# A change to a kernel

A Trainium2 kernel in Tile for eight cores. Each change is traced through the code before it is run; then its result is given, and at the end why.

## The inputs

From the reference program:

~~~python
D_MODEL = 1024
BATCH = 1
SEQ = 512
DEPTH = 2
N_EVEN = (DEPTH + 1) // 2
N_ODD = DEPTH // 2
ROPE_THETA = 10000.0
NORM_EPS = 1e-6
Q_BLOCK = 128
HG_W = D_MODEL // 2
HGRN_HEAD_DIM = 128
HGRN_HEADS = HG_W // HGRN_HEAD_DIM
HGRN_CHUNK = 64
MLA_NOPE_DIM = 128
MLA_ROPE_DIM = 64
MLA_V_DIM = 128
MLA_HEADS = (D_MODEL - HG_W) // MLA_V_DIM
MLA_Q_LORA = 3 * D_MODEL // 8
MLA_KV_LORA = D_MODEL // 4
MLA_QK_DIM = MLA_NOPE_DIM + MLA_ROPE_DIM
MLA_SCALE = MLA_QK_DIM ** -0.5
AB_SIZES = (HG_W,) * 5 + (MLA_Q_LORA, MLA_KV_LORA, MLA_ROPE_DIM)
AB_IN = sum(AB_SIZES)
AB_SPLITS = tuple(int(s) for s in np.cumsum(AB_SIZES)[:-1])
AB_MIX = HG_W + MLA_HEADS * MLA_V_DIM
DIFF_HEAD_DIM = 64
DIFF_HEADS = D_MODEL // (2 * DIFF_HEAD_DIM)
DIFF_SCALE = DIFF_HEAD_DIM ** -0.5
C_IN = 3 * D_MODEL
FFN_HIDDEN = ((8 * D_MODEL + 3 * 256 - 1) // (3 * 256)) * 256
kernel_name = 'hgrn2_mla_diffattn_hybrid_encoder'
F32 = jnp.float32
_drawn_inputs = setup_float32
def setup_float32(seed: int = 0) -> dict:
    key = jax.random.key(0)
    ks = jax.random.split(key, 22)
    def w(i, shape, fan_in):
        return jax.random.normal(ks[i], shape, F32) * (fan_in ** -0.5)
    def gain(i, shape):
        return 1.0 + 0.02 * jax.random.normal(ks[i], shape, F32)
    return {
        'x': jax.random.normal(ks[0], (BATCH, SEQ, D_MODEL), F32),
        'norm_attn': gain(1, (DEPTH, D_MODEL)),
        'norm_ffn': gain(2, (DEPTH, D_MODEL)),
        'ffn_w_gate': w(3, (DEPTH, D_MODEL, FFN_HIDDEN), D_MODEL),
        'ffn_w_up': w(4, (DEPTH, D_MODEL, FFN_HIDDEN), D_MODEL),
        'ffn_w_down': w(5, (DEPTH, FFN_HIDDEN, D_MODEL), FFN_HIDDEN),
        'ab_w_in': w(6, (N_EVEN, D_MODEL, AB_IN), D_MODEL),
        'hgrn_lower_bound': 0.5 * jax.random.normal(ks[7], (2, N_EVEN + 1, HG_W), F32),
        'hgrn_out_norm': gain(8, (N_EVEN, HG_W)),
        'mla_q_norm': gain(9, (N_EVEN, MLA_Q_LORA)),
        'mla_w_uq': w(10, (N_EVEN, MLA_Q_LORA, MLA_HEADS * MLA_QK_DIM), MLA_Q_LORA),
        'mla_kv_norm': gain(11, (N_EVEN, MLA_KV_LORA)),
        'mla_w_ukv': w(12, (N_EVEN, MLA_KV_LORA, MLA_HEADS * (MLA_NOPE_DIM + MLA_V_DIM)), MLA_KV_LORA),
        'ab_w_out': w(13, (N_EVEN, AB_MIX, D_MODEL), AB_MIX),
        'c_w_in': w(14, (N_ODD, D_MODEL, C_IN), D_MODEL),
        'diff_lambda_q1': 0.1 * jax.random.normal(ks[15], (N_ODD, DIFF_HEAD_DIM), F32),
        'diff_lambda_k1': 0.1 * jax.random.normal(ks[16], (N_ODD, DIFF_HEAD_DIM), F32),
        'diff_lambda_q2': 0.1 * jax.random.normal(ks[17], (N_ODD, DIFF_HEAD_DIM), F32),
        'diff_lambda_k2': 0.1 * jax.random.normal(ks[18], (N_ODD, DIFF_HEAD_DIM), F32),
        'diff_out_norm': gain(19, (N_ODD, 2 * DIFF_HEAD_DIM)),
        'c_w_out': w(20, (N_ODD, D_MODEL, D_MODEL), D_MODEL),
        'final_norm': gain(21, (D_MODEL,)),
    }
def setup_float32(seed=0):
    import zlib
    import numpy as np
    out = dict(_drawn_inputs(seed))
    spreads = {}
    factors = {'hgrn_out_norm': 34.011,
     'mla_q_norm': 8.0,
     'mla_kv_norm': 8.0,
     'diff_lambda_k2': 3.996,
     'diff_out_norm': 31.93,
     'final_norm': 7.573,
     'norm_ffn': 8.0}
    for name, (base, spread) in spreads.items():
        noise = np.random.default_rng([zlib.crc32(name.encode()), seed]).standard_normal(out[name].shape)
        drawn = base * np.exp(spread * noise) if base else spread * noise
        out[name] = __import__('jax').numpy.asarray(drawn.astype(out[name].dtype))
    for name, factor in factors.items():
        out[name] = (out[name] * factor).astype(out[name].dtype)
    return out
def setup_inputs():
    return {k: jnp.asarray(v).astype(jnp.bfloat16) for k, v in setup_float32(0).items()}
~~~

## The kernel

This version passes the check below. Parts that the changes do not touch are left out, as marked.

~~~python
import math
from contextlib import ExitStack
import ml_dtypes
import numpy as np
import concourse.bass as bass
from concourse import mybir
BF = mybir.dt.bfloat16
F32 = mybir.dt.float32
R32 = mybir.dt.float32r
U16 = mybir.dt.uint16
AF = mybir.ActivationFunctionType
ALU = mybir.AluOpType
AX = mybir.AxisListType
RG = [list(range(8))]
EPS = 1e-6
ALL = ("core_a", "core_b", "hbm")
def input_shard_spec():
    return {
        "ffn_w_gate": (None, None, ALL),
        "ffn_w_up": (None, None, ALL),
        "ffn_w_down": (None, ALL, None),
    }
def _tables():
# ... lines 24 to 31 left out
    feat_cs = np.stack([np.concatenate([fc, fc]), np.concatenate([fs, fs])], 1).astype(np.float32)
    rot = np.zeros((128, 128), np.float32)
    for b in (0, 64):
        for d in range(32):
            rot[b + 32 + d, b + d] = -1.0
            rot[b + d, b + 32 + d] = 1.0
    f = np.concatenate([fc, fs])
    mla_cs = np.stack([f, f[:, ::-1]]).astype(np.float32)
    mask = np.triu(np.ones((128, 128))).astype(np.uint16)
    return perm, mla_cs, feat_cs, rot.astype(bf), mask
def kernel(tc, ins, outs):
    nc = tc.nc
# ... lines 44 to 53 left out
    V, A, G, T, SY = nc.vector, nc.scalar, nc.gpsimd, nc.tensor, nc.sync
    with ExitStack() as es:
        wp = es.enter_context(tc.sbuf_pool(name="w", bufs=1))
        kp = es.enter_context(tc.sbuf_pool(name="keep", bufs=1))
        rp = es.enter_context(tc.sbuf_pool(name="r", bufs=2))
        ps = es.enter_context(tc.psum_pool(name="ps", bufs=4))
        ps2 = es.enter_context(tc.psum_pool(name="ps2", bufs=2))
        m0 = es.enter_context(ExitStack())
        ap = m0.enter_context(tc.sbuf_pool(name="m0", bufs=1))
        def pb(shape, dt=F32):
            return ps.tile(shape, dt, name="bank", tag="bank")
        def pd(shape, dt=F32):
            return ps2.tile(shape, dt, name="dbank", tag="dbank")
        xa = ap.tile([128, 4, 1024], BF, name="xa", tag="xa")
        for i in range(4):
            SY.dma_start(out=xa[:, i, :], in_=ins["x"][0][bass.ds(dr * (384 - 256 * i) + 128 * i, 128), :])
        rows = wp.tile([52, 128], BF, name="rows")
        rows0 = wp.tile([8, 128], BF, name="rows0")
        ident = wp.tile([128, 128], BF, name="ident")
        A.dma_start(out=ident[:], in_=perm_d[0])
        A.dma_start(out=rows0[:], in_=ins["norm_attn"][0].rearrange("(k p) -> k p", p=128))
        perm = wp.tile([128, 128], BF, name="perm")
        SY.dma_start(out=perm[:], in_=perm_d[bass.ds(dr, 1)].rearrange("o p f -> (o p) f"))
        rowsl = wp.tile([2, 128], BF, name="rowsl")
        SY.dma_start(
            out=rowsl[:], in_=ins["hgrn_lower_bound"][bass.ds(dr, 1), :, bass.ds(hd * 128, 128)].rearrange("o l p -> (o l) p")
        )
        wab = ins["ab_w_in"][0]
        wqfi = wp.tile([128, 3, 8, 128], BF, name="wqfi", tag="wqkv")
        wq, wf, wi = wqfi[:, 0], wqfi[:, 1], wqfi[:, 2]
        def load_unit(w, col):
            SY.dma_start(out=w, in_=wab[:, bass.ds(col, 128)].rearrange("(k p) n -> p k n", p=128))
        wown = wp.tile([128, 8, 1216], BF, name="wown", tag="wbig")
        wv_own = wab[:, 2048:3264].rearrange("(k p) n -> p k n", p=128)
        load_unit(wf, hd * 128 + dr * 512 + 512)
        SY.dma_start(out=wown[:, :, 896:1216], in_=wv_own[:, :, 896:1216])
        SY.dma_start(out=rows[0:16, :], in_=ins["norm_attn"][:].rearrange("l (k p) -> (l k) p", p=128))
        SY.dma_start(out=rows[16:32, :], in_=ins["norm_ffn"][:].rearrange("l (k p) -> (l k) p", p=128))
        SY.dma_start(out=rows[32:36, :], in_=ins["hgrn_out_norm"][0].rearrange("(k p) -> k p", p=128))
        SY.dma_start(out=rows[36:39, :], in_=ins["mla_q_norm"][0].rearrange("(k p) -> k p", p=128))
        SY.dma_start(out=rows[39:41, :], in_=ins["mla_kv_norm"][0].rearrange("(k p) -> k p", p=128))
        SY.dma_start(out=rows[41:44, :], in_=ins["diff_out_norm"][:].to_broadcast([3, 128]))
        SY.dma_start(out=rows[44:52, :], in_=ins["final_norm"][:].rearrange("(k p) -> k p", p=128))
        load_unit(wq, hd * 128)
        SY.dma_start(out=wown[:, :, 512:896], in_=wv_own[:, :, 512:896])
        wukv = wp.tile([128, 2, 256], BF, name="wukv")
        SY.dma_start(out=wukv[:], in_=ins["mla_w_ukv"][0][:, bass.ds(hd * 256, 256)].rearrange("(k p) n -> p k n", p=128))
        wuq = wp.tile([128, 3, 192], BF, name="wuq")
        SY.dma_start(out=wuq[:], in_=ins["mla_w_uq"][0][:, bass.ds(hd * 192, 192)].rearrange("(k p) n -> p k n", p=128))
        mcs = ap.tile([128, 512], F32, name="mcs")
        SY.dma_start(out=mcs[:], in_=mlacs_d[bass.ds(dr, 1)].rearrange("o p f -> (o p) f"))
        load_unit(wi, hd * 128 + 1536)
        lamr = wp.tile([128, 4, 64], BF, name="lamr")
        for j, n in enumerate(("diff_lambda_q1", "diff_lambda_k1", "diff_lambda_q2", "diff_lambda_k2")):
            SY.dma_start(out=lamr[:, j, :], in_=ins[n][0:1, :].to_broadcast([128, 64]))
        mask = wp.tile([128, 128], U16, name="mask")
        SY.dma_start(out=mask[:], in_=mask_d[:])
        xm = ap.tile([64, 1024], BF, name="xm")
        SY.dma_start(out=xm[:], in_=ins["x"][0][bass.ds(pid * 64, 64), :])
        SY.dma_start(out=wown[:, :, 0:512], in_=wv_own[:, :, 0:512])
        wout = [wp.tile([128, 8, 1024], BF, name="wout0"), None]
        wg, wu, wd = [], [], []
        def ffn_tiles(pool, l):
            wg.append(pool.tile([128, 8, 352], BF, name=f"wg{l}"))
            wu.append(pool.tile([128, 8, 352], BF, name=f"wu{l}"))
            wd.append(pool.tile([128, 3, 1024], BF, name=f"wd{l}"))
        ffn_tiles(wp, 0)
        def load_ffn(l, mm=None):
            for d in (
                SY.dma_start(out=wg[l][:], in_=ins["ffn_w_gate"][l].rearrange("(k p) n -> p k n", p=128)),
                SY.dma_start(out=wu[l][:], in_=ins["ffn_w_up"][l].rearrange("(k p) n -> p k n", p=128)),
                SY.dma_start(out=wd[l][:, 0:2, :], in_=ins["ffn_w_down"][l][0:256].rearrange("(k p) n -> p k n", p=128)),
                SY.dma_start(out=wd[l][0:96, 2, :], in_=ins["ffn_w_down"][l][256:352]),
            ):
                if mm is not None:
                    after(d, mm)
        SY.dma_start(out=wout[0][:], in_=ins["ab_w_out"][0].rearrange("(k p) n -> p k n", p=128))
        load_ffn(0)
        ones = wp.tile([128, 128], BF, name="ones")
        V.memset(ones[:], 1.0)
        wz = wp.tile([128, 512], BF, name="wz")
        G.memset(wz[:], 0.0)
        def warm(n, src=None):
            wb = pb([128, 512])
            for _ in range(n):
                T.matmul(wb[:], lhsT=ones[:], rhs=wz[:] if src is None else src, start=True, stop=True)
        ones32 = wp.tile([128, 128], F32, name="ones32")
        V.memset(ones32[:], 1.0)
        onesr = wp.tile([128, 128], R32, name="onesr")
        V.tensor_copy(out=onesr[:], in_=ones[:])
        ones15 = wp.tile([128, 128], BF, name="ones15")
        V.memset(ones15[:], 1.5)
        epst = wp.tile([128, 1], F32, name="epst")
        V.memset(epst[:], EPS)
        warm(12)
        def rstd_from_sum(dst, src, n):
            p = dst.shape[0]
            A.activation(out=dst, in_=src, func=AF.Ln, scale=1.0 / n, bias=epst[0:p, :])
            return A.activation(out=dst, in_=dst, func=AF.Exp, scale=-0.5)
        def table(name, after=None):
            ld = A.preload_act_table_set(name)
            if after is not None:
                tc.add_manual_dep(
                    ld.ins, after.ins.name, mybir.DependencyInfo(mybir.DependencyClass.NoSync, mybir.DependencyReason.DATA), reason="table order"
                )
            return ld
        table("natural_log_exp_and_others")
        gcol0 = wp.tile([128, 8], F32, name="gcol0")
        gps0 = pb([128, 8], BF)
        T.transpose(out=gps0[:], in_=rows0[:], identity=ident[0:8, 0:8])
        V.tensor_copy(out=gcol0[:], in_=gps0[:])
        ssa = ap.tile([128, 4], F32, name="ssa")
        for i in range(4):
            junk = rp.tile([128, 1024], BF, name="junk")
            A.activation(out=junk[:], in_=xa[:, i, :], func=AF.Square, accum_out=ssa[:, i : i + 1])
        ra = ap.tile([128, 4], F32, name="ra")
        rstd_from_sum(ra[:], ssa[:], 1024)
        hT = ap.tile([128, 8, 512], BF, name="hT")
# ... lines 172 to 185 left out
        dg = ap.tile([128, 4, 128], R32, name="dg", tag="dg")
        for i in range(4):
            V.tensor_scalar(out=dg[:, i, :], in0=perm[:], scalar1=ra[:, i : i + 1], scalar2=None, op0=ALU.mult)
        ve = ap.tile([128, 4], F32, name="ve")
        V.tensor_scalar(out=ve[:], in0=ssa[:], scalar1=256.0 * EPS / 1024, scalar2=256.0 * EPS * EPS, op0=ALU.mult, op1=ALU.add)
        dv = ap.tile([128, 4, 128], BF, name="dv")
        for i in range(4):
            G.tensor_scalar(out=dv[:, i, :], in0=perm[:], scalar1=ve[:, i : i + 1], scalar2=None, op0=ALU.mult)
        lcol = wp.tile([128, 2], F32, name="lcol")
        gpsl = pb([128, 2], BF)
        T.transpose(out=gpsl[:], in_=rowsl[:], identity=ident[0:2, 0:2])
        V.tensor_copy(out=lcol[:], in_=gpsl[:])
        lbt = wp.tile([128, 4], F32, name="lbt")
        V.tensor_sub(out=lbt[:, 0:1], in0=lcol[:, 1:2], in1=lcol[:, 0:1])
        V.tensor_scalar(out=lbt[:, 0:1], in0=lbt[:, 0:1], scalar1=80.0, scalar2=None, op0=ALU.min)
        A.activation(out=lbt[:, 1:2], in_=lbt[:, 0:1], func=AF.Exp)
        A.activation(out=lbt[:, 1:2], in_=lbt[:, 1:2], func=AF.Ln, bias=ones32[:, 0:1])
        A.activation(out=lbt[:, 2:3], in_=lbt[:, 1:2], func=AF.Exp, scale=-1.0)
        lbc = wp.tile([128, 2], F32, name="lbc")
        V.tensor_scalar(out=lbc[:, 0:1], in0=lbt[:, 2:3], scalar1=4.54e-5, scalar2=None, op0=ALU.max)
        V.tensor_sub(out=lbt[:, 3:4], in0=lbt[:, 0:1], in1=lbt[:, 1:2])
        V.tensor_scalar(out=lbc[:, 1:2], in0=lbt[:, 3:4], scalar1=math.log(128.0**-0.5), scalar2=None, op0=ALU.add)
# ... lines 208 to 213 left out
        rbc = ap.tile([128, 512], F32, name="rbc")
        A.copy(out=rbc[:], in_=rps[:])
        mr = ap.tile([128, 512], F32, name="mr", tag="dg")
        G.tensor_tensor(out=mr[:], in0=mcs[:], in1=rbc[:], op=ALU.mult)
        wkr = ap.tile([128, 8, 128], BF, name="wkr")
        G.tensor_copy(out=wkr[:, :, 0:64], in_=wown[:, :, 1152:1216])
        G.tensor_scalar(out=wkr[:, :, 64:96], in0=wown[:, :, 1184:1216], scalar1=-1.0, scalar2=None, op0=ALU.mult)
        G.tensor_copy(out=wkr[:, :, 96:128], in_=wown[:, :, 1152:1184])
        wuq32 = ap.tile([128, 3, 256], R32, name="wuq32")
        wukv32 = ap.tile([128, 2, 256], R32, name="wukv32")
        G.tensor_copy(out=wukv32[:], in_=wukv[:])
        G.tensor_copy(out=wuq32[:, :, 0:192], in_=wuq[:])
        G.tensor_scalar(out=wuq32[:, :, 192:224], in0=wuq[:, :, 160:192], scalar1=-1.0, scalar2=None, op0=ALU.mult)
        G.tensor_copy(out=wuq32[:, :, 224:256], in_=wuq[:, :, 128:160])
        fr = ap.tile([128, 512], F32, name="fr")
        V.tensor_tensor(out=fr[:], in0=fps[:], in1=rbc[:], op=ALU.mult)
        V.tensor_scalar(out=fr[:], in0=fr[:], scalar1=-80.0, scalar2=None, op0=ALU.max)
        fe = ap.tile([128, 512], F32, name="fe")
        A.activation(out=fe[:], in_=fr[:], func=AF.Exp, scale=-1.0)
        fB = ap.tile([128, 512], F32, name="fB")
        A.activation(out=fB[:], in_=fe[:], func=AF.Ln, bias=ones32[:, 0:1])
        fA = fe
        fA_ins = A.activation(out=fA[:], in_=fe[:], func=AF.Ln, scale=lbc[:, 0:1], bias=ones32[:, 0:1])
        cum = ap.tile([128, 512], F32, name="cum")
        V.tensor_tensor_scan(out=cum[:], data0=fA[:], data1=fB[:], initial=0.0, op0=ALU.add, op1=ALU.subtract)
        V.tensor_tensor(out=fr[:], in0=fr[:], in1=fB[:], op=ALU.add)
        kE = fr
        A.activation(out=kE[:], in_=fr[:], func=AF.Exp, scale=-1.0, bias=lbc[:, 1:2])
        kb = ap.tile([128, 512], BF, name="kb")
        G.tensor_tensor(out=kb[:], in0=kE[:], in1=rbc[:], op=ALU.mult)
        def silu(dst, x_, name):
            sh = [128, x_.shape[-1]]
            xc = ap.tile(sh, F32, name=name + "c")
            V.tensor_scalar(out=xc[:], in0=x_, scalar1=-80.0, scalar2=None, op0=ALU.max)
            A.activation(out=xc[:], in_=xc[:], func=AF.Exp, scale=-1.0)
            A.activation(out=xc[:], in_=xc[:], func=AF.Ln, bias=ones32[:, 0:1])
            A.activation(out=xc[:], in_=xc[:], func=AF.Exp, scale=-1.0)
            V.tensor_tensor(out=dst, in0=x_, in1=xc[:], op=ALU.mult)
        gcol = wp.tile([128, 52], F32, name="gcol")
        gps = pb([128, 52], BF)
        T.transpose(out=gps[:], in_=rows[:], identity=ident[0:52, 0:52])
        V.tensor_copy(out=gcol[:], in_=gps[:])
        def gain(base, n):
            return gcol[:, base : base + n]
# ... lines 258 to 261 left out
        def latent(src, nt, cols, n, gbase, name):
            sq_ = rp.tile([128, 1024], BF, name="junk")
# ... lines 264 to 272 left out
            t_ = ap.tile([128, cols], F32, name=name + "t")
            A.activation(out=t_[:], in_=sp_[:], func=AF.Ln, scale=1.0 / n)
            A.activation(out=t_[:], in_=t_[:], func=AF.Exp, scale=-0.5)
            c_ = ap.tile([128, nt, cols], R32, name=name)
# ... lines 277 to 283 left out
        ncr = ap.tile([128, 3], F32, name="ncr")
        V.tensor_scalar(out=ncr[:], in0=cum[:, 127:384:128], scalar1=-1.0, scalar2=None, op0=ALU.mult)
        for b in (256, 128, 64, 32, 16):
            nb = 256 // b
            E = rp.tile([128, 512], BF, name="E", tag="t1k", bufs=8)
# ... lines 289 to 294 left out
            else:
                D = rp.tile([128, 512], F32, name="D", tag="t2k", bufs=4)
# ... lines 297 to 304 left out
        D = rp.tile([128, 512], F32, name="D", tag="t2k", bufs=4)
        c3 = cum[:].rearrange("p (n b) -> p n b", b=16)
        d3 = D[:].rearrange("p (n b) -> p n b", b=16)
        V.tensor_tensor(out=d3, in0=c3, in1=c3[:, :, 7:8].to_broadcast([128, 32, 16]), op=ALU.subtract)
        Eq = rp.tile([128, 512], BF, name="Eq", tag="t1k", bufs=8)
        Ek = rp.tile([128, 512], BF, name="Ek", tag="t1k", bufs=8)
        A.activation(out=Eq[:], in_=D[:], func=AF.Exp)
        A.activation(out=Ek[:], in_=D[:], func=AF.Exp, scale=-1.0)
# ... lines 313 to 315 left out
        qs = ap.tile([128, 512], F32, name="qs")
        V.tensor_tensor(out=qs[:], in0=qps[:], in1=rbc[:], op=ALU.mult)
        qb = ap.tile([128, 512], BF, name="qb")
# ... lines 319 to 322 left out
        big = ap.tile([128, 4, 512], R32, name="big", tag="xa")
        kr = big[0:64, 0:3, :]
        kn = big[:, 3, :]
        V.tensor_tensor(out=kr[:, 0, :], in0=krp[0:64, :], in1=mr[0:64, :], op=ALU.mult)
        V.tensor_tensor(out=kr[:, 1, :], in0=krp[64:128, :], in1=mr[64:128, :], op=ALU.mult)
        G.tensor_tensor(out=kr[:, 2, :], in0=kr[:, 0, :], in1=kr[:, 1, :], op=ALU.add)
# ... lines 329 to 337 left out
        vb = ap.tile([128, 4, 128], BF, name="vb")
        A.copy(out=vb[:], in_=vps[:])
        lev = {}
        for b in (256, 128, 64, 32, 16):
            E = Es[b]
            L = ap.tile([128, 512], BF, name=f"L{b}")
# ... lines 344 to 350 left out
        q0 = ap.tile([128, 512], BF, name="q0")
        k0 = ap.tile([128, 512], BF, name="k0")
        V.tensor_tensor(out=q0[:], in0=Eq[:], in1=qb[:], op=ALU.mult)
        V.tensor_tensor(out=k0[:], in0=Ek[:], in1=kb[:], op=ALU.mult)
        li = 0.8 - 0.6 * math.exp(-0.3)
        lam = wp.tile([128, 4], F32, name="lam")
        lp = wp.tile([128, 2, 64], F32, name="lp")
        V.tensor_tensor(out=lp[:, 0, :], in0=lamr[:, 0, :], in1=lamr[:, 1, :], op=ALU.mult)
        V.tensor_tensor(out=lp[:, 1, :], in0=lamr[:, 2, :], in1=lamr[:, 3, :], op=ALU.mult)
        V.tensor_reduce(out=lam[:, 0:2], in_=lp[:], axis=AX.X, op=ALU.add)
        A.activation(out=lam[:, 0:2], in_=lam[:, 0:2], func=AF.Exp)
        V.tensor_sub(out=lam[:, 2:3], in0=lam[:, 1:2], in1=lam[:, 0:1])
        V.tensor_scalar(out=lam[:, 3:4], in0=lam[:, 2:3], scalar1=-li, scalar2=None, op0=ALU.add)
        dgain = wp.tile([128, 1], F32, name="dgain")
        V.tensor_scalar(out=dgain[:], in0=gcol[:, 41:42], scalar1=1.0 - li, scalar2=None, op0=ALU.mult)
# ... lines 366 to 368 left out
        xT = kp.tile([128, 8, 64], F32, name="xT", tag="res", bufs=2)
        A.copy(out=xT[:], in_=tx[:])
        def norm_stats(x_):
            s_ = rp.tile([128, 8, 64], BF, name="nsq", tag="t1k", bufs=8)
            A.activation(out=s_[:], in_=x_[:], func=AF.Square)
            sp_ = pb([128, 64])
            for k in range(8):
                T.matmul(sp_[:], lhsT=ones[:], rhs=s_[:, k, :], start=(k == 0), stop=(k == 7))
            r_ = rp.tile([128, 64], F32, name="nr")
            return r_, rstd_from_sum(r_[:], sp_[:], 1024)
        rm, _ = norm_stats(xT)
        hmT = ap.tile([128, 8, 64], BF, name="hmT")
        xg = rp.tile([128, 8, 64], F32, name="nxg", tag="t2k", bufs=4)
        V.tensor_tensor(out=xg[:], in0=xT[:], in1=gain(0, 8).unsqueeze(2).to_broadcast([128, 8, 64]), op=ALU.mult)
        V.tensor_tensor(out=hmT[:], in0=xg[:], in1=rm[:].unsqueeze(1).to_broadcast([128, 8, 64]), op=ALU.mult)
        ckb = ap.tile([128, 2, 512], BF, name="ckb")
        G.tensor_copy(out=ckb[:], in_=ckv[:])
# ... lines 386 to 388 left out
        A.copy(out=kn, in_=knp[:])
# ... lines 390 to 393 left out
        qn = ap.tile([128, 256], R32, name="qn")
        A.copy(out=qn[:], in_=qnp[:, 0, :])
        qr = ap.tile([64, 3, 256], R32, name="qr")
        V.tensor_tensor(out=qr[:, 0, :], in0=qnp[0:64, 1, :], in1=mcs[0:64, 0:256], op=ALU.mult)
        V.tensor_tensor(out=qr[:, 1, :], in0=qnp[64:128, 1, :], in1=mcs[64:128, 0:256], op=ALU.mult)
        V.tensor_tensor(out=qr[:, 2, :], in0=qr[:, 0, :], in1=qr[:, 1, :], op=ALU.add)
# ... lines 400 to 404 left out
        vm = ap.tile([128, 4, 128], BF, name="vm")
        A.copy(out=vm[:], in_=vmp[:])
        Adiag = ap.tile([128, 4, 128], BF, name="Adiag")
# ... lines 408 to 424 left out
        V.copy_predicated(out=Adiag[:], mask=mask[:].unsqueeze(1).to_broadcast([128, 4, 128]), data=sps[:])
        Aoff = ap.tile([128, 6, 128], BF, name="Aoff")
# ... lines 427 to 434 left out
        A.copy(out=Aoff[:, 0:4, :], in_=o2[:])
        V.tensor_copy(out=Aoff[:, 4:6, :], in_=o1[:])
# ... lines 437 to 446 left out
        ob = ap.tile([128, 4, 128], BF, name="ob")
        A.copy(out=ob[:], in_=ops_[:])
        snd = ap.tile([128, 8, 2, 64], BF, name="snd")
        G.memset(snd[:], 0.0)
        pes, nms = [], []
        for i in range(2):
# ... lines 453 to 455 left out
            nm = rp.tile([128, 4], F32, name="nm")
            V.tensor_reduce(out=nm[:, 0:1], in_=sp[:], axis=AX.X, op=ALU.max)
            A.activation(out=nm[:, 1:2], in_=nm[:, 0:1], func=AF.Copy, scale=-msc)
            pe = rp.tile([128, 512], BF, name="pe", tag="t1k", bufs=8)
# ... lines 460 to 467 left out
        gs = ap.tile([128, 256], F32, name="gs")
        A.copy(out=gs[:], in_=gpsm[:].rearrange("p a b -> p (a b)"))
        gT = ap.tile([128, 4, 64], F32, name="gT")
        silu(gT[:].rearrange("p a b -> p (a b)"), gs[:], "gs")
        pTs = []
        for i in range(2):
            pm = rp.tile([128, 128], BF, name="pm")
# ... lines 475 to 478 left out
            pT = rp.tile([128, 4, 128], BF, name="pT", tag="t1k", bufs=8)
            A.copy(out=pT[:], in_=tpp[:])
            pTs.append(pT)
        otp = pb([128, 4, 128], BF)
        for i in range(4):
            T.transpose(out=otp[:, i, :], in_=ob[:, i, :], identity=perm[:])
        for i in range(4):
            V.tensor_copy(out=snd[:, bass.ds(dr * (6 - 4 * i) + 2 * i, 2), 0, :], in_=otp[:, i, :].rearrange("p (a b) -> p a b", a=2))
# ... lines 487 to 492 left out
        def fold(w, gbase):
            G.tensor_tensor(out=w, in0=w, in1=gain(gbase, 8).unsqueeze(2).to_broadcast([128, 8, w.shape[-1]]), op=ALU.mult)
        def fold_ffn(l):
            fold(wg[l][:], 16 + 8 * l)
            fold(wu[l][:], 16 + 8 * l)
        fold_ffn(0)
        def fresh_h():
            h0 = kp.tile([128, 8, 256], BF, name="h0")
            h1 = kp.tile([128, 8, 256], BF, name="h1")
            ra_ = kp.tile([128, 8, 64], F32, name="rall")
            return h0, h1, ra_
        def ag(cc, sem, dst, src):
            return cc.remote_dma_broadcast_einops(dst, src, remote_sem=sem, repeat="R p f -> S p R f")
        def a2a(cc, sem, dst, src):
            return cc.remote_dma_broadcast_einops(dst, src, remote_sem=sem, rearrange="R p S f -> S p R f")
        def rows_of(h, k):
            return h[k // 4][:].rearrange("p r (k t) -> p r k t", t=64)[:, :, k % 4, :]
        def publish(cc, sems, h, nx, halves, early, after_stats=None):
            inc = []
            for b, (y, base) in enumerate(halves):
                y = y()
                xb = rp.tile([128, 4, 64], BF, name=f"xb{b}")
                V.tensor_tensor(out=xb[:], in0=y, in1=base[:, 4 * b : 4 * b + 4, :], op=ALU.add)
                inc.append(ag(cc, sems[b], h[b][:], xb[:].rearrange("p a b -> p (a b)")))
                V.tensor_tensor(out=nx[:, 4 * b : 4 * b + 4, :], in0=y, in1=base[:, 4 * b : 4 * b + 4, :], op=ALU.add)
            cc.wait_inc(sems[0], inc[0], acquire=[h[0][:]])
            warm(4, xb[:].rearrange("p a b -> p (a b)").unsqueeze(1).to_broadcast([128, 2, 256]))
            state = early(h)
            r_, last = norm_stats(nx)
            inc.append(ag(cc, sems[2], h[2][:], r_[:]))
            if after_stats is not None:
                table(after_stats, last)
            for b in (1, 2):
                cc.wait_inc(sems[b], inc[b], acquire=[h[b][:]])
            return state
        def proj_part(tiles, ws, h, k0, k1):
            for z, w in zip(tiles, ws):
                for k in range(k0, k1):
                    mm = T.matmul(z[:], lhsT=w(k), rhs=rows_of(h, k), start=(k == 0), stop=(k == 7))
            return mm
        def ffn_ws(l):
            return [lambda k: wg[l][:, k, 0:128], lambda k: wu[l][:, k, 0:128]]
        def ffn_early(l):
            def go(h):
                tiles = [pb([128, 8, 64]) for _ in range(2)]
                proj_part(tiles, ffn_ws(l), h, 0, 4)
                return tiles
            return go
        def qkv_ws():
            return [lambda k, j=j: wqkv[:, j, k, :] for j in range(3)]
        def qkv_early(h):
            tiles = [pb([128, 8, 64]) for _ in range(3)]
            proj_part(tiles, qkv_ws(), h, 0, 4)
            return tiles
        rcv = ap.tile([128, 8, 128], BF, name="rcv")
        h = fresh_h()
        x1 = kp.tile([128, 8, 64], F32, name="x1", tag="res", bufs=2)
        with tc.collective(replica_groups=RG, shared_outs=[rcv[:], h[0][:], h[1][:], h[2][:]], sems=4) as cc:
# ... lines 551 to 555 left out
            osum = ap.tile([128, 4, 64], F32, name="osum")
            V.tensor_tensor(out=osum[:], in0=rv[:, :, 0, 0, :], in1=rv[:, :, 1, 0, :], op=ALU.add)
            mixT = kp.tile([128, 8, 64], BF, name="mixT")
            V.tensor_tensor(out=mixT[:, 4:8, :], in0=rv[:, :, 0, 1, :], in1=rv[:, :, 1, 1, :], op=ALU.add)
            osq = ap.tile([128, 4, 64], BF, name="osq")
            A.activation(out=osq[:], in_=osum[:], func=AF.Square)
            ssp = pb([128, 4, 64])
            T.matmul(ssp[:], lhsT=ones[:], rhs=osq[:], start=True, stop=True)
            ors = ap.tile([128, 256], F32, name="ors")
            rstd_from_sum(ors[:], ssp[:].rearrange("p a b -> p (a b)"), 128)
# ... lines 566 to 568 left out
            for j in range(8):
                for k in range(4, 8):
                    T.matmul(ypa[:, j, :], lhsT=wout[0][:, k, j * 128 : (j + 1) * 128], rhs=mixT[:, k, :], start=(k == 4), stop=(k == 7))
            V.tensor_tensor(out=mixT[:, 0:4, :], in0=osum[:], in1=ors[:].rearrange("p (a b) -> p a b", b=64), op=ALU.mult)
            xh = rp.tile([128, 8, 64], F32, name="xh", tag="t2k", bufs=4)
            V.tensor_tensor(out=xh[:], in0=ypa[:], in1=xT[:], op=ALU.add)
            def half_proj(w, src, b, k0, k1):
                y = pb([128, 4, 64])
                for j in range(4):
                    for k in range(k0, k1):
                        c = (4 * b + j) * 128
                        T.matmul(y[:, j, :], lhsT=w[:, k, c : c + 128], rhs=src[:, k, :], start=(k == k0), stop=(k == k1 - 1))
                return y[:]
            state = publish(
                cc,
                sm[1:4],
                h,
                x1,
                [(lambda b=b: half_proj(wout[0], mixT, b, 0, 4), xh) for b in range(2)],
                ffn_early(0),
                "silu_and_others",
            )
        m0.close()
        ap = es.enter_context(tc.sbuf_pool(name="m1", bufs=1, reuse_waits="tile"))
        def after(dma, ins):
            tc.add_manual_dep(
                dma.ins, ins.ins.name, mybir.DependencyInfo(mybir.DependencyClass.Sync, mybir.DependencyReason.DATA), reason="late load"
            )
        def ffn(l, h, x_, name, state, late=None):
            rb = h[2][:].rearrange("p a b -> p (a b)")
            hid = ap.tile([128, 3, 512], BF, name="hid")
            for m, n in ((0, 128), (1, 128), (2, 96)):
                if m == 0:
                    gp, up = state
                    mm = proj_part(state, ffn_ws(l), h, 4, 8)
                    if late is not None:
                        late(mm)
                        fold_qkv()
                else:
                    gp, up = pb([128, 8, 64]), pb([128, 8, 64])
                    for z, w in ((gp, wg[l]), (up, wu[l])):
                        for k in range(8):
                            T.matmul(z[0:n], lhsT=w[:, k, m * 128 : m * 128 + n], rhs=rows_of(h, k), start=(k == 0), stop=(k == 7))
                gt = rp.tile([128, 512], F32, name="gt", tag="t2k", bufs=4)
                V.tensor_tensor(out=gt[0:n, :], in0=gp[0:n].rearrange("p a b -> p (a b)"), in1=rb[0:n], op=ALU.mult)
                sg = rp.tile([128, 512], F32, name="sg", tag="t2k", bufs=4)
                last = A.activation(out=sg[0:n, :], in_=gt[0:n, :], func=AF.Silu)
                V.tensor_tensor(out=sg[0:n, :], in0=sg[0:n, :], in1=rb[0:n], op=ALU.mult)
                V.tensor_tensor(out=hid[0:n, m, :], in0=up[0:n].rearrange("p a b -> p (a b)"), in1=sg[0:n, :], op=ALU.mult)
            table("natural_log_exp_and_others", last)
            def down(dst, j, ms):
                for m in ms:
                    n = 96 if m == 2 else 128
                    T.matmul(dst, lhsT=wd[l][0:n, m, j * 128 : (j + 1) * 128], rhs=hid[0:n, m, :], start=(m == 0), stop=(m == 2))
            yps = [ap.tile([128, 8, 4, 64], BF, name=f"yp{b}") for b in range(2)]
            yrs = [ap.tile([128, 8, 256], BF, name=f"yr{b}") for b in range(2)]
            def evac(j, src):
                dst = yps[j // 4][:, :, j % 4, :]
                src = src.rearrange("p (a b) -> p a b", b=64)
                if j % 2:
                    A.copy(out=dst, in_=src)
                else:
                    V.tensor_copy(out=dst, in_=src)
            def half(b):
                if b == 0:
                    dps = [pd([128, 2, 512]) for _ in range(2)]
                    for j in range(4):
                        down(dps[j // 2][:, j % 2, :], j, (0, 1))
                    for j in range(4):
                        down(dps[j // 2][:, j % 2, :], j, (2,))
                    for q_ in range(2):
                        dst = yps[0][:, :, 2 * q_ : 2 * q_ + 2, :].rearrange("p s k t -> p k s t")
                        src = dps[q_][:].rearrange("p k (s t) -> p k s t", t=64)
                        if q_:
                            A.copy(out=dst, in_=src)
                        else:
                            V.tensor_copy(out=dst, in_=src)
                else:
                    for j in range(4, 8):
                        dp = pb([128, 512])
                        down(dp[:], j, (0, 1, 2))
                        evac(j, dp[:])
            def summed(b):
                y = pb([128, 4, 64])
                for r in range(8):
                    T.matmul(y[:].rearrange("p a b -> p (a b)"), lhsT=ident[:], rhs=yrs[b][:, r, :], start=(r == 0), stop=(r == 7))
                return y[:]
            if l == 0:
                h2 = fresh_h()
                dsts = [h2[0][:], h2[1][:], h2[2][:]]
            else:
                falls = [ap.tile([64, 8, 512], BF, name=f"fall{b}") for b in range(2)]
                dsts = [f[:] for f in falls]
            nx = kp.tile([128, 8, 64], F32, name=name, tag="res", bufs=2)
            with tc.collective(replica_groups=RG, shared_outs=[yrs[0][:], yrs[1][:]] + dsts, sems=2 + len(dsts)) as cc:
                sm = cc.sems
                inc = []
                for b in range(2):
                    half(b)
                    inc.append(a2a(cc, sm[b], yrs[b][:], yps[b][:].rearrange("p s k t -> p s (k t)")))
                def arrive(b):
                    cc.wait_inc(sm[b], inc[b], acquire=[yrs[b][:]])
                    return summed(b)
                if l == 0:
                    st = publish(cc, sm[2:5], h2, nx, [(lambda b=b: arrive(b), x_) for b in range(2)], qkv_early)
                    return h2, nx, st
                ftp = pd([64, 8, 128], BF)
                for b in range(2):
                    y = arrive(b)
                    V.tensor_tensor(out=nx[:, 4 * b : 4 * b + 4, :], in0=y, in1=x_[:, 4 * b : 4 * b + 4, :], op=ALU.add)
                    fg = rp.tile([128, 4, 64], BF, name=f"fg{b}")
                    V.tensor_tensor(
# ... lines 681 to 685 left out
                    for k in range(4):
                        T.transpose(out=ftp[:, 4 * b + k, :], in_=fg[:, k, :], identity=ident[:])
                s_ = rp.tile([128, 8, 64], BF, name="nsq", tag="t1k", bufs=8)
                A.activation(out=s_[:], in_=nx[:], func=AF.Square)
# ... lines 690 to 692 left out
                fr_ = rp.tile([64, 1], F32, name="fr_")
                rstd_from_sum(fr_[:], fs[:, 0:1], 1024)
                inc2 = []
                for b in range(2):
                    fo = ap.tile([64, 512], BF, name=f"fo{b}")
                    src = ftp[:, 4 * b : 4 * b + 4, :].rearrange("p a b -> p (a b)")
                    if b:
                        A.activation(out=fo[:], in_=src, func=AF.Copy, scale=fr_[:])
                    else:
                        V.tensor_scalar(out=fo[:], in0=src, scalar1=fr_[:], scalar2=None, op0=ALU.mult)
                    inc2.append(ag(cc, sm[2 + b], falls[b][:], fo[:]))
                for b in range(2):
                    cc.wait_inc(sm[2 + b], inc2[b], acquire=[falls[b][:]])
                return falls
        ffn_tiles(ap, 1)
        featcs = ap.tile([128, 2, 512], F32, name="featcs")
        rot = ap.tile([128, 128], BF, name="rot")
        wqkv = wp.tile([128, 3, 8, 128], BF, name="wqkv", tag="wqkv")
        wout[1] = wp.tile([128, 8, 1024], BF, name="wout1", tag="wbig")
        def late0(mm):
            for j in range(3):
                after(
                    SY.dma_start(
                        out=wqkv[:, j], in_=ins["c_w_in"][0][:, bass.ds(pid * 128 + j * 1024, 128)].rearrange("(k p) n -> p k n", p=128)
                    ),
                    mm,
                )
            after(SY.dma_start(out=featcs[:], in_=featcs_d[:]), mm)
            after(SY.dma_start(out=rot[:], in_=rot_d[:]), mm)
            after(SY.dma_start(out=wout[1][:], in_=ins["c_w_out"][0].rearrange("(k p) n -> p k n", p=128)), mm)
        def fold_qkv():
            for j in range(3):
                fold(wqkv[:, j], 8)
        h, x2, state = ffn(0, h, x1, "x2", state, late0)
        rb = h[2][:].rearrange("p a b -> p (a b)")
        sc = 64.0**-0.5
        zbs, qk = [], []
        ws = qkv_ws()
        mm = proj_part(state[0:2], ws[0:2], h, 4, 8)
        load_ffn(1, mm)
        zps = [z[:].rearrange("p a b -> p (a b)") for z in state]
        def evac_z(j):
            zb = rp.tile([128, 512], BF, name="zb", tag="t1k", bufs=8)
            A.copy(out=zb[:], in_=zps[j])
            zbs.append(zb)
        z1s, zrs = [], []
        for j in range(2):
            evac_z(j)
            z1 = rp.tile([128, 512], F32, name="z1", tag="t2k", bufs=4)
            V.tensor_tensor(out=z1[:], in0=zps[j], in1=featcs[:, 0, :], op=ALU.mult)
            z1s.append(z1)
            zr = pd([128, 512])
            T.matmul(zr[:], lhsT=rot[:], rhs=zbs[j][:], start=True, stop=True)
            zrs.append(zr)
            if j == 0:
                proj_part(state[2:3], ws[2:3], h, 4, 8)
        for j in range(2):
            z2 = rp.tile([128, 512], F32, name="z2", tag="t2k", bufs=4)
            V.tensor_tensor(out=z2[:], in0=zrs[j][:], in1=featcs[:, 1, :], op=ALU.mult)
            zo = ap.tile([128, 512], BF, name=f"zo{j}")
            if j == 0:
                V.tensor_tensor(out=zo[:], in0=z1s[j][:], in1=z2[:], op=ALU.add)
            else:
                V.tensor_tensor(out=z2[:], in0=z1s[j][:], in1=z2[:], op=ALU.add)
                V.tensor_tensor(out=zo[:], in0=z2[:], in1=rb, op=ALU.mult)
            qk.append(zo)
        evac_z(2)
        vt = zbs[2]
        fold_ffn(1)
        rcp = pb([128, 4])
        for i in range(4):
            T.matmul(rcp[:, i : i + 1], lhsT=rb[0:1, i * 128 : (i + 1) * 128], rhs=ones32[0:1, 0:1], start=True, stop=True)
        rcol = ap.tile([128, 3, 4], F32, name="rcol")
        V.tensor_copy(out=rcol[:, 0, :], in_=rcp[:])
        V.tensor_scalar(out=rcol[:, 1, :], in0=rcp[:], scalar1=sc, scalar2=None, op0=ALU.mult)
        V.tensor_scalar(out=rcol[:, 2, :], in0=rcp[:], scalar1=-sc, scalar2=None, op0=ALU.mult)
        vp = pb([128, 4, 128], BF)
        for i in range(4):
            T.transpose(out=vp[:, i, :], in_=vt[:, i * 128 : (i + 1) * 128], identity=ident[:])
        vd = ap.tile([128, 4, 128], BF, name="vd")
        for i in range(4):
            A.activation(out=vd[:, i, :], in_=vp[:, i, :], func=AF.Copy, scale=rcol[:, 0, i : i + 1])
        odT = ap.tile([128, 8, 64], BF, name="odT")
        pes2, dgs = [], []
        def scores(i):
            s2 = pd([128, 2, 512])
            for c in range(2):
                T.matmul(
                    s2[:, c, :], lhsT=qk[0][64 * c : 64 * c + 64, i * 128 : (i + 1) * 128], rhs=qk[1][64 * c : 64 * c + 64, :], start=True, stop=True
                )
            nm = rp.tile([128, 8], F32, name="nm2")
            V.tensor_reduce(out=nm[:, 0:2], in_=s2[:], axis=AX.X, op=ALU.max)
            A.activation(out=nm[:, 2:4], in_=nm[:, 0:2], func=AF.Copy, scale=rcol[:, 2, i : i + 1])
            pe = rp.tile([128, 2, 512], BF, name="pe2")
            for c in range(2):
                A.activation(
                    out=pe[:, c, :], in_=s2[:, c, :], func=AF.Exp, scale=rcol[:, 1, i : i + 1], bias=nm[:, 2 + c : 3 + c], accum_out=nm[:, 4 + c : 5 + c]
                )
            V.reciprocal(out=nm[:, 6:8], in_=nm[:, 4:6])
            dd = rp.tile([128, 2, 128], BF, name="dd")
            V.tensor_scalar(out=dd[:, 0, :], in0=ident[:], scalar1=nm[:, 6:7], scalar2=None, op0=ALU.mult)
            V.tensor_scalar(out=dd[:, 1, :], in0=ident[:], scalar1=nm[:, 7:8], scalar2=lam[:, 3:4], op0=ALU.mult, op1=ALU.mult)
            pes2.append(pe)
            dgs.append(dd)
        aTs = {}
        def flip(i):
            tpp = pb([128, 4, 128])
            for kt in range(4):
                for c in range(2):
                    T.matmul(tpp[:, kt, :], lhsT=pes2[i][:, c, kt * 128 : (kt + 1) * 128], rhs=dgs[i][:, c, :], start=(c == 0), stop=(c == 1))
            aT = rp.tile([128, 4, 128], BF, name="aT", tag="t1k", bufs=8)
            if i % 2:
                A.copy(out=aT[:], in_=tpp[:])
            else:
                V.tensor_copy(out=aT[:], in_=tpp[:])
            aTs[i] = aT
        def attend(i, dst):
            for kt in range(4):
                T.matmul(dst, lhsT=vd[:, kt, :], rhs=aTs[i][:, kt, :], start=(kt == 0), stop=(kt == 3))
        def finish(op_, i0, n):
            osq2 = rp.tile([128, 384], BF, name="osq2")[:, 0:n]
            A.activation(out=osq2, in_=op_, func=AF.Square)
            ss2 = pb([128, n])
            T.matmul(ss2[:], lhsT=ones[:], rhs=osq2, start=True, stop=True)
            og2 = rp.tile([128, 384], F32, name="og2")[:, 0:n]
            V.tensor_scalar(out=og2, in0=op_, scalar1=dgain[:], scalar2=None, op0=ALU.mult)
            r2 = rp.tile([128, 384], F32, name="r2")[:, 0:n]
            rstd_from_sum(r2, ss2[:], 128)
            V.tensor_tensor(out=odT[:, 2 * i0 : 2 * i0 + n // 64, :].rearrange("p a b -> p (a b)"), in0=og2, in1=r2, op=ALU.mult)
# ... lines 822 to 837 left out
        rcv2 = ap.tile([128, 8, 64], BF, name="rcv2")
        h = fresh_h()
        x3 = kp.tile([128, 8, 64], F32, name="x3", tag="res", bufs=2)
        with tc.collective(replica_groups=RG, shared_outs=[rcv2[:], h[0][:], h[1][:], h[2][:]], sems=4) as cc:
# ... lines 842 to 844 left out
            cc.wait_inc(sm[0], n_, acquire=[rcv2[:]])
            state = publish(
                cc, sm[1:4], h, x3, [(lambda b=b: half_proj(wout[1], rcv2, b, 0, 8), x2) for b in range(2)], ffn_early(1), "silu_and_others"
            )
        falls = ffn(1, h, x3, "x4", state)
        for b in range(2):
            SY.dma_start(out=out[0][:, 512 * b : 512 * b + 512].rearrange("(r t) d -> t r d", r=8), in_=falls[b][:])
~~~

## The check

Each version is built for the chip and then run in the instruction-level simulator with its race detector on. The run must end, and the outputs must be finite and agree with the reference within bounds. A version can fail by a data race, a semaphore race, a deadlock, NaN or inf, wrong values, a read of memory that it has not written, or a refusal by the build. The simulator fills memory that was never written with NaN and refuses most reads of bytes that still belong to an earlier tile. Tile gives a tile its slot at its first write; tiles of one tag take their slots in the order in which the code first writes them, while other ready work may be reordered; a deadlock over slots is found when the kernel is built.

## Change 1, to the kernel above

~~~diff
--- before.py
+++ after.py
@@ -57,8 +57,8 @@
         kp = es.enter_context(tc.sbuf_pool(name="keep", bufs=1))
         rp = es.enter_context(tc.sbuf_pool(name="r", bufs=2))
         ps = es.enter_context(tc.psum_pool(name="ps", bufs=4))
-        ps2 = es.enter_context(tc.psum_pool(name="ps2", bufs=2))
         m0 = es.enter_context(ExitStack())
+        ps2 = m0.enter_context(tc.psum_pool(name="ps2", bufs=2))
         ap = m0.enter_context(tc.sbuf_pool(name="m0", bufs=1))
         def pb(shape, dt=F32):
             return ps.tile(shape, dt, name="bank", tag="bank")
@@ -539,9 +539,9 @@
                 return tiles
             return go
         def qkv_ws():
-            return [lambda k, j=j: wqkv[:, j, k, :] for j in range(3)]
+            return [lambda k, j=j: wqkv[:, j, k, :] for j in (1, 0)]
         def qkv_early(h):
-            tiles = [pb([128, 8, 64]) for _ in range(3)]
+            tiles = [pb([128, 8, 64]) for _ in range(2)]
             proj_part(tiles, qkv_ws(), h, 0, 4)
             return tiles
         rcv = ap.tile([128, 8, 128], BF, name="rcv")
@@ -590,6 +590,11 @@
             )
         m0.close()
         ap = es.enter_context(tc.sbuf_pool(name="m1", bufs=1, reuse_waits="tile"))
+        ps3 = es.enter_context(tc.psum_pool(name="ps3", bufs=4, reuse_waits="tile"))
+        def pc(shape, dt=F32):
+            return ps3.tile(shape, dt, name="cbank", tag="cbank")
+        identr = ap.tile([128, 128], R32, name="identr")
+        G.tensor_copy(out=identr[:], in_=ident[:])
         def after(dma, ins):
             tc.add_manual_dep(
                 dma.ins, ins.ins.name, mybir.DependencyInfo(mybir.DependencyClass.Sync, mybir.DependencyReason.DATA), reason="late load"
@@ -631,18 +636,12 @@
                     V.tensor_copy(out=dst, in_=src)
             def half(b):
                 if b == 0:
-                    dps = [pd([128, 2, 512]) for _ in range(2)]
+                    dps = [pc([128, 512]) for _ in range(4)]
                     for j in range(4):
-                        down(dps[j // 2][:, j % 2, :], j, (0, 1))
+                        down(dps[j][:], j, (0, 1))
                     for j in range(4):
-                        down(dps[j // 2][:, j % 2, :], j, (2,))
-                    for q_ in range(2):
-                        dst = yps[0][:, :, 2 * q_ : 2 * q_ + 2, :].rearrange("p s k t -> p k s t")
-                        src = dps[q_][:].rearrange("p k (s t) -> p k s t", t=64)
-                        if q_:
-                            A.copy(out=dst, in_=src)
-                        else:
-                            V.tensor_copy(out=dst, in_=src)
+                        down(dps[j][:], j, (2,))
+                        evac(j, dps[j][:])
                 else:
                     for j in range(4, 8):
                         dp = pb([128, 512])
@@ -672,7 +671,7 @@
                 if l == 0:
                     st = publish(cc, sm[2:5], h2, nx, [(lambda b=b: arrive(b), x_) for b in range(2)], qkv_early)
                     return h2, nx, st
-                ftp = pd([64, 8, 128], BF)
+                ftp = pc([64, 8, 128], BF)
                 for b in range(2):
                     y = arrive(b)
                     V.tensor_tensor(out=nx[:, 4 * b : 4 * b + 4, :], in0=y, in1=x_[:, 4 * b : 4 * b + 4, :], op=ALU.add)
@@ -707,6 +706,7 @@
         ffn_tiles(ap, 1)
         featcs = ap.tile([128, 2, 512], F32, name="featcs")
         rot = ap.tile([128, 128], BF, name="rot")
+        rotr = ap.tile([128, 128], R32, name="rotr")
         wqkv = wp.tile([128, 3, 8, 128], BF, name="wqkv", tag="wqkv")
         wout[1] = wp.tile([128, 8, 1024], BF, name="wout1", tag="wbig")
         def late0(mm):
@@ -719,45 +719,43 @@
                 )
             after(SY.dma_start(out=featcs[:], in_=featcs_d[:]), mm)
             after(SY.dma_start(out=rot[:], in_=rot_d[:]), mm)
-            after(SY.dma_start(out=wout[1][:], in_=ins["c_w_out"][0].rearrange("(k p) n -> p k n", p=128)), mm)
+            G.tensor_copy(out=rotr[:], in_=rot[:])
         def fold_qkv():
             for j in range(3):
                 fold(wqkv[:, j], 8)
         h, x2, state = ffn(0, h, x1, "x2", state, late0)
         rb = h[2][:].rearrange("p a b -> p (a b)")
         sc = 64.0**-0.5
-        zbs, qk = [], []
-        ws = qkv_ws()
-        mm = proj_part(state[0:2], ws[0:2], h, 4, 8)
+        mm = proj_part(state, qkv_ws(), h, 4, 8)
         load_ffn(1, mm)
-        zps = [z[:].rearrange("p a b -> p (a b)") for z in state]
-        def evac_z(j):
-            zb = rp.tile([128, 512], BF, name="zb", tag="t1k", bufs=8)
-            A.copy(out=zb[:], in_=zps[j])
-            zbs.append(zb)
-        z1s, zrs = [], []
+        after(SY.dma_start(out=wout[1][:], in_=ins["c_w_out"][0].rearrange("(k p) n -> p k n", p=128)), mm)
+        kT = ap.tile([128, 512], BF, name="kT")
+        qT = ap.tile([128, 512], BF, name="qT")
+        zcs = []
         for j in range(2):
-            evac_z(j)
-            z1 = rp.tile([128, 512], F32, name="z1", tag="t2k", bufs=4)
-            V.tensor_tensor(out=z1[:], in0=zps[j], in1=featcs[:, 0, :], op=ALU.mult)
-            z1s.append(z1)
-            zr = pd([128, 512])
-            T.matmul(zr[:], lhsT=rot[:], rhs=zbs[j][:], start=True, stop=True)
-            zrs.append(zr)
+            z = state[j][:].rearrange("p a b -> p (a b)")
+            zc = ap.tile([128, 2, 512], R32, name=f"zc{j}")
+            for i in range(2):
+                V.tensor_tensor(out=zc[:, i, :], in0=z, in1=featcs[:, i, :], op=ALU.mult)
+            zcs.append(zc)
+        vps_ = pb([128, 4, 128])
+        def v_tiles(lo, hi):
+            for i in range(lo, hi):
+                for k in range(8):
+                    T.matmul(vps_[:, i, :], lhsT=rows_of(h, k)[:, 2 * i : 2 * i + 2, :], rhs=wqkv[:, 2, k, :], start=(k == 0), stop=(k == 7))
+        def rope(j):
+            zr = pc([128, 512])
+            T.matmul(zr[:], lhsT=identr[:], rhs=zcs[j][:, 0, :], start=True, stop=False)
+            T.matmul(zr[:], lhsT=rotr[:], rhs=zcs[j][:, 1, :], start=False, stop=True)
             if j == 0:
-                proj_part(state[2:3], ws[2:3], h, 4, 8)
-        for j in range(2):
-            z2 = rp.tile([128, 512], F32, name="z2", tag="t2k", bufs=4)
-            V.tensor_tensor(out=z2[:], in0=zrs[j][:], in1=featcs[:, 1, :], op=ALU.mult)
-            zo = ap.tile([128, 512], BF, name=f"zo{j}")
-            if j == 0:
-                V.tensor_tensor(out=zo[:], in0=z1s[j][:], in1=z2[:], op=ALU.add)
+                V.tensor_tensor(out=kT[:], in0=zr[:], in1=rb, op=ALU.mult)
             else:
-                V.tensor_tensor(out=z2[:], in0=z1s[j][:], in1=z2[:], op=ALU.add)
-                V.tensor_tensor(out=zo[:], in0=z2[:], in1=rb, op=ALU.mult)
-            qk.append(zo)
-        evac_z(2)
-        vt = zbs[2]
+                A.copy(out=qT[:], in_=zr[:])
+        v_tiles(0, 1)
+        rope(0)
+        v_tiles(1, 2)
+        rope(1)
+        v_tiles(2, 4)
         fold_ffn(1)
         rcp = pb([128, 4])
         for i in range(4):
@@ -766,30 +764,24 @@
         V.tensor_copy(out=rcol[:, 0, :], in_=rcp[:])
         V.tensor_scalar(out=rcol[:, 1, :], in0=rcp[:], scalar1=sc, scalar2=None, op0=ALU.mult)
         V.tensor_scalar(out=rcol[:, 2, :], in0=rcp[:], scalar1=-sc, scalar2=None, op0=ALU.mult)
-        vp = pb([128, 4, 128], BF)
-        for i in range(4):
-            T.transpose(out=vp[:, i, :], in_=vt[:, i * 128 : (i + 1) * 128], identity=ident[:])
         vd = ap.tile([128, 4, 128], BF, name="vd")
         for i in range(4):
-            A.activation(out=vd[:, i, :], in_=vp[:, i, :], func=AF.Copy, scale=rcol[:, 0, i : i + 1])
+            A.activation(out=vd[:, i, :], in_=vps_[:, i, :], func=AF.Copy, scale=rcol[:, 0, i : i + 1])
         odT = ap.tile([128, 8, 64], BF, name="odT")
         pes2, dgs = [], []
         def scores(i):
-            s2 = pd([128, 2, 512])
+            nm = rp.tile([128, 8], F32, name="nm2")
+            pe = rp.tile([128, 2, 512], BF, name="pe2")
+            dd = rp.tile([128, 2, 128], BF, name="dd")
             for c in range(2):
-                T.matmul(
-                    s2[:, c, :], lhsT=qk[0][64 * c : 64 * c + 64, i * 128 : (i + 1) * 128], rhs=qk[1][64 * c : 64 * c + 64, :], start=True, stop=True
-                )
-            nm = rp.tile([128, 8], F32, name="nm2")
-            V.tensor_reduce(out=nm[:, 0:2], in_=s2[:], axis=AX.X, op=ALU.max)
-            A.activation(out=nm[:, 2:4], in_=nm[:, 0:2], func=AF.Copy, scale=rcol[:, 2, i : i + 1])
-            pe = rp.tile([128, 2, 512], BF, name="pe2")
-            for c in range(2):
+                s2 = pc([128, 512])
+                T.matmul(s2[:], lhsT=qT[64 * c : 64 * c + 64, i * 128 : (i + 1) * 128], rhs=kT[64 * c : 64 * c + 64, :], start=True, stop=True)
+                V.tensor_reduce(out=nm[:, c : c + 1], in_=s2[:], axis=AX.X, op=ALU.max)
+                V.tensor_scalar(out=nm[:, 2 + c : 3 + c], in0=nm[:, c : c + 1], scalar1=rcol[:, 2, i : i + 1], scalar2=None, op0=ALU.mult)
                 A.activation(
-                    out=pe[:, c, :], in_=s2[:, c, :], func=AF.Exp, scale=rcol[:, 1, i : i + 1], bias=nm[:, 2 + c : 3 + c], accum_out=nm[:, 4 + c : 5 + c]
+                    out=pe[:, c, :], in_=s2[:], func=AF.Exp, scale=rcol[:, 1, i : i + 1], bias=nm[:, 2 + c : 3 + c], accum_out=nm[:, 4 + c : 5 + c]
                 )
             V.reciprocal(out=nm[:, 6:8], in_=nm[:, 4:6])
-            dd = rp.tile([128, 2, 128], BF, name="dd")
             V.tensor_scalar(out=dd[:, 0, :], in0=ident[:], scalar1=nm[:, 6:7], scalar2=None, op0=ALU.mult)
             V.tensor_scalar(out=dd[:, 1, :], in0=ident[:], scalar1=nm[:, 7:8], scalar2=lam[:, 3:4], op0=ALU.mult, op1=ALU.mult)
             pes2.append(pe)
@@ -801,7 +793,7 @@
                 for c in range(2):
                     T.matmul(tpp[:, kt, :], lhsT=pes2[i][:, c, kt * 128 : (kt + 1) * 128], rhs=dgs[i][:, c, :], start=(c == 0), stop=(c == 1))
             aT = rp.tile([128, 4, 128], BF, name="aT", tag="t1k", bufs=8)
-            if i % 2:
+            if i in (0, 3):
                 A.copy(out=aT[:], in_=tpp[:])
             else:
                 V.tensor_copy(out=aT[:], in_=tpp[:])
~~~

### Trace

1. The hunks in order.
 - ps2 (tag "dbank", 2 slots of [128,2,512] F32, two banks each) moves from `es` into `m0`.
 - `qkv_ws` yields weights in order (1, 0); `qkv_early` takes 2 "bank" tiles, not 3.
 - After `m0.close()`: pool ps3, tag "cbank", 4 slots; `identr` [128,128] R32 in m1.
 - `half(0)`: four [128,512] tiles from `pc`, evacuated by `evac`.
 - `ftp` comes from `pc`.
 - New tile `rotr`, written in `late0`; the wout1 load moves after `load_ffn(1, mm)`.
 - Rope: multiply by the tables first, then two R32 matmuls per tensor; v is projected token-major into `vps_`.
 - `vd` reads `vps_`; the old transposes go.
 - `scores`: one bank per c; the negated maximum moves from A to V.
 - `flip`: the choice of engine changes.

2. PSUM space. ps holds 4 banks. ps2 holds 2 x 2 = 4. Is there room for ps3's 4? `m0.close()` pops ap, then ps2, and ps3 opens afterwards, so the peak is 8 banks. F32 [128,512] is 2048 bytes, one bank. `ftp` is 8 * 128 * 2 = 2048 bytes, one bank. It fits.

3. Does anything printed still call `pd` after the close? The uses in `half`, `ftp`, the rope and `scores` are all replaced. Lines 681-685, 690-692, 822-837 and 842-844 are left out and cannot be judged. No printed line after the close calls `pd`.

4. SBUF. m1 gains identr 512, rotr 512, zc0 and zc1 at 4096 each; kT and qT replace zo0 and zo1. That is about 9 KiB. A sum of the printed tiles: wp about 67 KB, kp 15 KB, rp about 38 KB, m1 about 65 KB before. That gives roughly 186 KB, then 195 KB, against about 208 KiB. The margin is about 17 KB, so the total is not close.

5. `half(0)`. For j = 0..3, `down(dps[j][:], j, (0, 1))` starts group j in its own bank, and `down(..., (2,))` adds m=2 with stop. Does another start clear a group still open? The Trainium skill's PSUM page says that `first_mm` clears bits in one bank only; the four open groups are in four banks. `evac(j, ...)` with j//4 = 0 writes `yps[0][:, :, j, :]`, [128,8,64], from a source viewed as 8 x 64. The four writes cover k = 0..3, as the two double copies did. Closed.

6. cbank slots. Layer 0: 4 dps, all evacuated. Then zr twice, then `scores` two per i. Layer 1: 4 dps, then ftp. Does a fifth tile wait on a reader queued behind it? ftp's first transpose follows `arrive(0)`, which needs yps[0] evacuated, and so the dps already read. In `scores`, each s2 is read by a reduce and an Exp that need nm, rcol and a `pe2` slot. No cycle.

7. "bank" slots in layer 0's publish: y0, y1, wb and state0 fill four. state1 takes a slot freed once V has read y0 or warm is done, and norm_stats' sp_ takes another. Then vps_ goes into a freed bank while state0 and state1 live. rcp takes a fourth, or state0's after the `zc` multiplies. vps_ is held until `vd`, which needs `rcol`, which needs `rcp`. Can rcp be starved? At most state0, state1 and vps_ are live, leaving one. Closed.

8. Order of q and k. `qkv_ws` is (1, 0), so state[0] is k and state[1] is q. `proj_part(state, qkv_ws(), h, 4, 8)` keeps that pairing, and only k==0 starts, in the early part. `rope(0)` writes `kT` multiplied by rb; `rope(1)` writes `qT` unscaled. Before, qk[1] (k) had rb and qk[0] (q) had not. rcol[:,1] and rcol[:,2] still carry q's token scale. The order agrees.

9. Rope algebra. Before: z*cos + sin*(rot.T z). Now: z*cos + rot.T(sin*z). These agree only if sin is the same at d and d+32. `feat_cs` repeats fs over two 64-row heads; the build of fs is left out. The MLA path bears on it: `wkr` forms a half-rotation with the minus sign in the weights, and mcs multiplies cos rows 0-63 and sin rows 64-127. In `rot` the sign is in the matrix as well. For a rotation preserving pairs (d, d+32), the two sines have to be equal. So the swap holds for a proper rope table.

10. New R32 operands. `identr` is written by `G.tensor_copy` from BF ident, as `wukv32` is from BF; both tiles are SBUF. `rotr` is copied from rot after its DMA. `zc` is written by V into R32, with z as the only PSUM input and featcs in SBUF. Both matmul operands are R32 and N = 512. Start is on identr and stop on rotr, in one bank. With out = lhsT.T @ rhs, `rotr` as lhsT keeps the old orientation, and identity gives z*cos. Closed.

11. Who writes rotr before use? `late0` creates the rot DMA and then the G copy in program order, so Tile sees the read after write. G's next traced work, `fold_qkv`, may queue behind it. The rot DMA waits on `mm`, which is already traced and does not depend on G's later work. No cycle.

12. v_tiles. `rows_of(h,k)` is [128, r=8, t=64]. Slice 2i:2i+2 gives 2 x 64 = 128 tokens, strides 256 and 1. For i=0 the tokens are r 0-1; for i=3, r 6-7. Output `vps_[:, i, :]` is [128 tokens, 128 features]. Old: v feature-major in order r*64+t, transposed in chunks of 128: the same layout. Four groups share a bank; does i=1's start harm i=0? i=0 finished with k=7, and only bits are cleared. PE program order keeps the groups serial even with `rope` between them, which uses another bank. `wqkv[:, 2]` is loaded and folded for j=2 as before.

13. Is a two-free-dimension stationary operand legal? Earlier printed lhsT slices have one free dimension. The Trainium skill's SBUF page describes an operand as a start address with step/count pairs up to 4-D, partition in dim 0, which covers [128,2,64]. A builder shape check on lhsT cannot be excluded from the printed lines; this remains a small risk.

14. Scores. nm columns: c, 2+c, 4+c, 6-7. For c=0: reduce into column 0, product into 2, Exp with bias column 2, accumulator 4. For c=1: 1, 3, 5. `V.reciprocal` reads 4:6 after both. Every column is written before it is read. c=0 uses partitions 0-63 and c=1 64-127: different row tiles, which the skill forbids writing one bank together; each s2 has its own slot and bank, and reuse waits for the readers. Column 2+c is now max * (-sc * r), the old value. pe2, dd and nm2 keep two slots each. Closed.

15. wout1. Its slot "wbig" was wown's, last read in the first phase. The DMA now waits on the later mm, and `half_proj(wout[1], ...)` reads it in the third collective, after the write in program order. The extended life of h0/h1 in v_tiles ends before the next `fresh_h` tiles, which share those slots, are granted and offered as shared_outs. Closed. `flip` only swaps the copy engine between A and V, both able to read PSUM.

16. Weighing. No printed access lacks a writer or an order. The riskiest new access is the strided lhsT in `v_tiles`, which writes `vps_`; the slice [128,2,64] has 128 columns, matching the output. Smaller risks are the unseen lines that might call `pd`, the unseen fs table, and `reuse_waits` on a PSUM pool. The forecast is a pass.

Verdict before the run: it passes the check (chance of passing: 83 in 100).

### Result

The version was refused by the build.

~~~text
AssertionError: matmul: the stationary operand (lhsT) lowers to [[2048, 128], [256, 2], [1, 64]], which must be a [K, M] pattern with exactly one free dimension (got 3 dims including the partition dim); slice or rearrange lhsT so its free dims merge (the compiler back end: "RHS AP can only have one free dimension")
~~~

## Trying a fix

Step 13 named this risk: `v_tiles` passes `rows_of(h, k)[:, 2 * i : 2 * i + 2, :]` as `lhsT`. Its row is 2048 elements, its two r blocks lie 256 apart and hold 64 each, so [256, 2] and [1, 64] cannot merge. Each stationary operand must take one r.

~~~diff
--- before.py
+++ after.py
@@ -742,6 +742,9 @@
         def v_tiles(lo, hi):
             for i in range(lo, hi):
-                for k in range(8):
-                    T.matmul(vps_[:, i, :], lhsT=rows_of(h, k)[:, 2 * i : 2 * i + 2, :], rhs=wqkv[:, 2, k, :], start=(k == 0), stop=(k == 7))
+                for a in range(2):
+                    for k in range(8):
+                        T.matmul(
+                            vps_[64 * a : 64 * a + 64, i, :], lhsT=rows_of(h, k)[:, 2 * i + a, :], rhs=wqkv[:, 2, k, :], start=(k == 0), stop=(k == 7)
+                        )
         def rope(j):
             zr = pc([128, 512])
~~~

Each `lhsT` is now 128 by 64 with unit step, and a = 0, 1 fill partitions 0-63 and 64-127 in the old token order. Each group of eight finishes before the next start, so clearing bits harms no sum. No space is added. New in `v_tiles` is an output starting at partition 64, a legal column tile. Hidden until now: SBUF space, slot order with the left-out lines, and the sine tables. These leave moderate risk; a pass is likelier. Chance of passing: 77 in 100.

The patched version passed the check.

The patched version passed, so the refusal is gone, and so is the doubt over an output that starts at partition 64; it was not run on a chip. The patch cures the fault for the check and keeps v token-major, interleaved with `rope`, without the old transposes. It gives up the single matmul for each k and pair of r: 64 matmuls with a 64-column stationary operand now stand in place of 32.

## Why change 1 failed

The deciding rule comes from the message: the stationary operand must be a [K, M] pattern with exactly one free dimension. Two free dims such as [256, 2] and [1, 64] merge only where the outer step equals the inner step times the inner count, here 64. In the printed lines before the change, `rows_of` stood only as `rhs`, and v was projected feature-major and then transposed.

On a chip. The build refuses this version, so no program exists and nothing reaches a chip.

The trace in hindsight. Step 13 went wrong. It asked the right question, "Is a two-free-dimension stationary operand legal?", and answered from the skill's general form of an operand, which "covers [128,2,64]". A general encoding of step/count pairs does not settle what a matmul accepts as its stationary operand. The step then left the builder's shape check as "a small risk".

Step 12 had already written "strides 256 and 1" with 64 tokens per r, which show that the dims cannot merge. The printed `proj_part` passes `rows_of(h, k)` only as `rhs`, and step 13 itself noted that the earlier printed `lhsT` slices have one free dimension. That contrast is no proof of the rule, but it made this operand the main doubt.

Step 16 did call it the riskiest new access, yet closed it on the column count: 2 * 64 = 128 fits the output but says nothing of the pattern.

The run showed no second fault. The rope, `scores`, `half` and ps3 changes stand as they were in the patched version, which passed.

To carry over. When a change passes a sliced view as a matmul's `lhsT`, write out its steps and counts and check that the free dims merge into one. A matching column count does not show this.
